# A change to a kernel

A Trainium2 kernel in Tile for eight cores. Each change is traced through the code before it is run; then its result is given, and at the end why.

## The inputs

From the reference program:

~~~python
D_MODEL = 2048
BATCH = 1
SEQ = 256
DEPTH = 1
MIX_WIDTH = D_MODEL
DA_WIDTH = MIX_WIDTH // 2
RW_WIDTH = MIX_WIDTH - DA_WIDTH
DA_HEADS = 8
DA_V_DIM = DA_WIDTH // DA_HEADS
DA_QK_DIM = DA_V_DIM // 2
RW_HEAD_SIZE = 64
RW_HEADS = RW_WIDTH // RW_HEAD_SIZE
RW_DECAY_LORA = 64
RW_A_LORA = 64
RW_GATE_LORA = 160
IN_COLS = 3 * DA_WIDTH + 3 * RW_WIDTH
Q_BLOCK = 128
N_GROUPS = 4
EXPERTS_PER_GROUP = 8
N_EXPERTS = N_GROUPS * EXPERTS_PER_GROUP
TOP_K_IN_GROUP = 2
D_EXPERT = 512
MOE_BLOCK = 128
NORM_EPS = 1e-6
LN_X_EPS = 64e-5
kernel_name = 'hybrid_diffattn_rwkv7_hmoe'
~~~

The reference program's inputs, by name, type and shape, before any split over the cores:

~~~text
x: bfloat16 [1, 256, 2048]
g_mix: bfloat16 [1, 2048]
w_in: bfloat16 [1, 2048, 6144]
w_out: bfloat16 [1, 2048, 2048]
da_lambda_q1: bfloat16 [1, 64]
da_lambda_k1: bfloat16 [1, 64]
da_lambda_q2: bfloat16 [1, 64]
da_lambda_k2: bfloat16 [1, 64]
da_subln_g: bfloat16 [1, 128]
rw_mu_x: bfloat16 [1, 3, 2048]
rw_mu_rkv: bfloat16 [1, 3, 1024]
rw_w0: bfloat16 [1, 1024]
rw_w1: bfloat16 [1, 2048, 64]
rw_w2: bfloat16 [1, 64, 1024]
rw_a0: bfloat16 [1, 1024]
rw_a1: bfloat16 [1, 2048, 64]
rw_a2: bfloat16 [1, 64, 1024]
rw_g1: bfloat16 [1, 2048, 160]
rw_g2: bfloat16 [1, 160, 1024]
rw_k_k: bfloat16 [1, 1024]
rw_k_a: bfloat16 [1, 1024]
rw_r_k: bfloat16 [1, 16, 64]
rw_ln_w: bfloat16 [1, 1024]
rw_ln_b: bfloat16 [1, 1024]
g_ffn: bfloat16 [1, 2048]
moe_w_group: bfloat16 [1, 2048, 4]
moe_b_group: bfloat16 [1, 4]
moe_w_expert: bfloat16 [1, 2048, 32]
moe_b_expert: bfloat16 [1, 4, 8]
moe_w_gate: bfloat16 [1, 32, 2048, 512]
moe_w_up: bfloat16 [1, 32, 2048, 512]
moe_w_down: bfloat16 [1, 32, 512, 2048]
g_final: bfloat16 [2048]
~~~

## The kernel

This version passes the check below. Parts that the changes do not touch are left out, as marked.

~~~python
import math
import numpy as np
import ml_dtypes
from concourse import mybir
import concourse.bass as bass
from concourse.masks import make_identity
from concourse.libnrt import PhysicalAddress, get_dma_mask_from_physical, logical_to_physical_core_id
BF = mybir.dt.bfloat16
F32 = mybir.dt.float32
F32R = mybir.dt.float32r
ALU = mybir.AluOpType
ACT = mybir.ActivationFunctionType
AX = mybir.AxisListType
GROUP = [list(range(8))]
DEPSYNC = mybir.DependencyInfo(mybir.DependencyClass.Sync, mybir.DependencyReason.DATA)
LAM_INIT = 0.8 - 0.6 * math.exp(0.0)
CH = 64
# ... lines 18 to 29 left out
        "moe_w_gate": (None, E, None, None), "moe_w_up": (None, E, None, None),
        "moe_w_down": (None, E, None, None),
    }
# ... lines 33 to 58 stand in the diff
    cb_np, al_np = _consts()
    cb_d = nc.inline_tensor(cb_np)
    al_d = nc.inline_tensor(al_np)
    pid = D.partition_id()
    K = 1024
    Q, R1, RING, WK = 0, 32 * K, 84 * K, 148 * K
    class Place:
        def __init__(self, pool, segs):
            self.pool, self.segs, self.named = pool, [list(x) for x in segs], {}
        def tile(self, shape, dt, name, offset=None):
            nb = (int(np.prod(shape[1:])) * (2 if dt == BF else 4) + 31) // 32 * 32
            if offset is None and name in self.named:
                offset = self.named[name]
            if offset is None:
                seg = next(x for x in self.segs if x[0] + nb <= x[1])
                offset = seg[0]
                seg[0] += nb
                self.named[name] = offset
            return self.pool.tile(list(shape), dt, name=name, offset=offset)
    with tc.sbuf_pool(name="keep", bufs=1) as kp, tc.sbuf_pool(name="arena", bufs=1) as ar:
# ... lines 79 to 81 left out
        wk = Place(ar, [(WK, WK + 38 * K)])
        def ps(shape=(128, 512), dt=F32, w="A"):
            n = int(np.prod(shape[1:]))
            full = pools[w].tile([128, 512 if dt == F32 else 1024], dt, tag="bank", name="bank")
            ap = full[0:shape[0], 0:n]
            if len(shape) == 3:
                ap = ap.rearrange("p (a b) -> p a b", a=shape[1])
            elif len(shape) == 4:
                ap = ap.rearrange("p (a b c) -> p a b c", a=shape[1], b=shape[2])
            return ap
        idb_t = kp.tile([128, 128], BF, name="idb_t")
        idf_t = kp.tile([128, 128], F32, name="idf_t")
        idb, idf = idb_t[:], idf_t[:]
        for t_ in (idb, idf):
            P.memset(t_, 0.0)
            make_identity(nc, t_, nomemset=True)
        xt = ep.tile([128, 2, 2048], BF, name="xt", offset=RING + 32 * K)
        for b in range(2):
            D.dma_start(out=xt[:, b], in_=ins["x"][0, b * 128:(b + 1) * 128, :])
        gm = wk.tile([128, 16], BF, name="gm")
        S.dma_start(out=gm[:], in_=ins["g_mix"][0].rearrange("(p k) -> p k", p=128))
        mux = wk.tile([128, 3, 16], BF, name="mux")
        S.dma_start(out=mux[:], in_=ins["rw_mu_x"][0].rearrange("m (p k) -> p m k", p=128))
        lr = ep.tile([128, 16 * 36], BF, name="lr", offset=RING + 40 * K)
        l_w = lr[:, 0:128].rearrange("p (k c) -> p k c", k=16)
        l_a = lr[:, 128:256].rearrange("p (k c) -> p k c", k=16)
        l_g = lr[:, 256:576].rearrange("p (k c) -> p k c", k=16)
# ... lines 109 to 114 stand in the diff
        win = {q: ep.tile([128, 16, 128], F32R, name=f"win{q}", offset=o) for q, o in ((3, R1 + 28 * K), (4, R1 + 36 * K), (5, R1 + 44 * K))}
        def load_win(q, ks=slice(0, 16)):
            return D.dma_start(out=wb[q][:, ks], in_=ins["w_in"][0].rearrange("(p k) c -> p k c", p=128)[:, ks, bass.ds(pid * 128 + 1024 * q, 128)])
        load_win(3)
        cb = kp.tile([128, cb_np.shape[1]], BF, name="cb")
        D.dma_start(out=cb[:], in_=cb_d[:, :])
        load_win(4)
        load_win(5)
        pr = wk.tile([16, 128], BF, name="pr")
        P.memset(pr[:], 0.0)
        def load_pr():
            P.dma_start(out=pr[0:3, :], in_=ins["rw_mu_rkv"][0])
            for i, n in enumerate(("rw_w0", "rw_a0", "rw_k_k", "rw_k_a", "rw_ln_w", "rw_ln_b")):
                P.dma_start(out=pr[3 + i:4 + i, :], in_=ins[n][0:1, :])
            P.dma_start(out=pr[9:10, :], in_=ins["rw_r_k"][0].rearrange("h n -> (h n)").rearrange("(o n) -> o n", o=1))
        load_pr()
        w2w = kp.tile([128, 128], BF, name="w2w")
        w2a = kp.tile([128, 128], BF, name="w2a")
        g2 = kp.tile([128, 2, 128], BF, name="g2")
        V.memset(w2w[:], 0.0)
        V.memset(w2a[:], 0.0)
        V.memset(g2[:], 0.0)
# ... lines 137 to 148 stand in the diff
        eps6, eps_ln, one_b, mhalf = eps_t[:, 0:1], eps_t[:, 1:2], eps_t[:, 3:4], eps_t[:, 4:5]
        ones_t = kp.tile([128, 128], F32, name="ones_t")
        V.memset(ones_t[:], 1.0)
        ones = ones_t[:]
        onesr_t = kp.tile([128, 128], F32R, name="onesr_t")
        V.tensor_copy(onesr_t[:], ones)
        onesr = onesr_t[:]
        onesb_t = kp.tile([128, 128], BF, name="onesb_t")
        V.memset(onesb_t[:], 1.0)
        onesb = onesb_t[:]
        hold = kp.tile([1, 8], BF, name="hold")
        iot_t = kp.tile([128, 64], F32, name="iot_t")
        P.iota(iot_t[:], pattern=[[1, 64]], base=0, channel_multiplier=0, allow_small_or_imprecise_dtypes=True)
# ... lines 162 to 165 left out
        pidv = V.partition_id()
# ... lines 167 to 176 left out
        for t_ in raws:
            V.memset(t_[:, 0:1], 0.0)
# ... lines 179 to 181 left out
        LW = ep.tile([128, 16, 128], F32R, name="LW", offset=R1 + 12 * K)
        zsrc = ep.tile([128, 16, 56], F32, name="zsrc", offset=R1 + 20 * K)
        P.memset(zsrc[:], 0.0)
        P.tensor_copy(LW[:, :, 72:128], zsrc[:])
# ... lines 186 to 192 stand in the diff
        vt = wk.tile([128, 2, 128], F32, name="vt")
        cfx = wk.tile([128, 3, 128], F32R, name="cfx")
        blk1, c1, c2 = cfx[:, 0], cfx[:, 1], cfx[:, 2]
# ... lines 196 to 198 left out
        ms.__enter__()
        gmf = wk.tile([128, 16], F32, name="gmf")
        V.tensor_copy(gmf[:], gm[:])
# ... lines 202 to 208 stand in the diff
        P.memset(wr[:], 0.0)
        grow = kp.tile([1, 512], BF, name="grow")
        brow = kp.tile([1, 40], BF, name="brow")
        P.memset(brow[:], -1e30)
        XT = ep.tile([128, 16, 256], F32R, name="XT", offset=Q)
        ssx = wk.tile([128, 2], F32, name="ssx")
        junk = ep.tile([128, 2048], BF, name="junk", offset=RING + 44 * K)
        XH = ep.tile([128, 16, 256], BF, name="XH", offset=Q + 16 * K)
        XL = ep.tile([128, 16, 256], BF, name="XL", offset=Q + 24 * K)
# ... lines 218 to 250 left out
        estk = estk_t[:]
        prb = ps((128, 256), w="D")
        T.matmul(prb, lhsT=ones, rhs=dg[:].rearrange("p b c -> p (b c)"), start=True, stop=True)
        rbc = kp.tile([128, 256], F32, name="rbc")
# ... lines 255 to 257 left out
        S.copy(rbc[:], prb)
# ... lines 259 to 262 left out
                S.activation(XH[:, kt], pts[k4][:, k, :], ACT.Copy, scale=gmf[:, kt:kt + 1])
        def low(k4):
            for k in range(4):
# ... lines 266 to 279 stand in the diff
        mm(pr0, win[3], 0, 8)
        pp1 = ps((128, 256))
        V.tensor_tensor(sc[:, 1:257], pl, rbc[:], op=ALU.mult)
        low(1)
        pz = ps((128, 256), w="D")
        T.matmul(pz, lhsT=c1, rhs=sc[:, 1:257], start=True, stop=False)
        T.matmul(pz, lhsT=c2, rhs=sc[:, 0:256], start=False, stop=True)
        mm(pr0, win[3], 8, 16)
        S.copy(win[5][:, 0:8], wb[5][:, 0:8])
        ppt = ps((128, 16), BF)
        T.transpose(ppt, pr[:], idb[0:16, 0:16])
        prm = kp.tile([128, 16], F32, name="prm")
# ... lines 292 to 295 left out
        omka = kp.tile([128, 1], F32, name="omka")
        V.tensor_scalar(omka[:], c_ka, -1.0, 1.0, op0=ALU.mult, op1=ALU.add)
        mm(pp1, win[4], 0, 16)
# ... lines 299 to 305 stand in the diff
        S.activation(ze[:], ze[:], ACT.Ln, bias=one_b)
        S.activation(zl[0:32, :], ze[0:32, :], ACT.Exp, scale=-1.0)
        S.activation(zl[64:96, :], ze[64:96, :], ACT.Exp, scale=-1.0)
        zl_done = V.tensor_scalar(zl[0:32, :], zl[0:32, :], 2.0, -1.0, op0=ALU.mult, op1=ALU.add)
        with tc.collective(replica_groups=GROUP, shared_outs=[zwa[:], zg[:]], sems=1) as cc:
            (recv,) = cc.sems
            inc = 0
            for dst, src in ((zwa[0:64, :], zl[0:8, :]), (zwa[64:128, :], zl[32:40, :]),
# ... lines 314 to 321 stand in the diff
        late.append((pr2[0:1, :], ins["da_subln_g"][0:1, :]))
# ... lines 323 to 330 stand in the diff
        late.append((grow[:, 256:512], ins["g_final"].rearrange("(o n) -> o n", o=1)))
        late.append((brow[:, 0:4], ins["moe_b_group"][0:1, :]))
        late.append((brow[:, 8:40], ins["moe_b_expert"][0].rearrange("g e -> (g e)").rearrange("(o n) -> o n", o=1)))
# ... lines 334 to 336 left out
        def stream(parts):
            for o, i in parts:
                dm = D.dma_start(out=o, in_=i)
                ahead = (4 if len(wdmas) < 40 else 4) if len(wdmas) < LATE else 6
                if len(wdmas) >= ahead:
                    tc.add_manual_dep(dm.ins, wdmas[-ahead].ins.name, DEPSYNC, reason="pace")
# ... lines 343 to 346 left out
        def load_piece(kind, e, off):
# ... lines 348 to 350 left out
            if kind != "d":
                src = ins["moe_w_gate" if kind == "g" else "moe_w_up"][0, e].rearrange("(k p) c -> p k c", p=128)
                stream([(w[:, 2 * q:2 * q + 2], src[:, 2 * q:2 * q + 2]) for q in range(8)])
            elif e % 2:
                parts = []
                for n in range(4):
                    for f in (e - 1, e):
                        src = ins["moe_w_down"][0, f].rearrange("(k p) c -> p k c", p=128)
# ... lines 359 to 362 left out
        for pr_ in range(2):
            order += [(k, e) for k in "gu" for e in (2 * pr_, 2 * pr_ + 1)]
            order += [("d", 2 * pr_), ("d", 2 * pr_ + 1)]
        slots = [RING + 16 * K * i for i in range(4)] + [Q, Q + 16 * K, R1 + 36 * K, WK, R1 + 20 * K] + [RING + 16 * K * i for i in range(3)]
# ... lines 367 to 371 left out
        def shifted(i, pp):
            raw = raws[i]
            V.tensor_tensor(raw[:, 1:257], pp, rbc[:], op=ALU.mult)
            df = wk.tile([128, 256], F32, name="df")
            V.tensor_tensor(df[:], raw[:, 0:256], raw[:, 1:257], op=ALU.subtract)
            o = wk.tile([128, 256], F32, name=f"rkv{i}")
            V.scalar_tensor_tensor(o[:], df[:], c_mu[i], raw[:, 1:257], op0=ALU.mult, op1=ALU.add)
# ... lines 379 to 384 stand in the diff
        m2off = [R1 + 22 * K]
        def wt(name, shape=(128, 256), dt=F32, at=None):
            nb = int(np.prod(shape[1:])) * (2 if dt == BF else 4)
            nb = (nb + 31) // 32 * 32
            o = moff[0] if at is None else at
            if at is None:
                moff[0] += nb
            return ep.tile(list(shape), dt, name=name, offset=o)
        def wt2(name, shape=(128, 256), dt=F32):
            nb = (int(np.prod(shape[1:])) * (2 if dt == BF else 4) + 31) // 32 * 32
            m2off[0] += nb
            return ep.tile(list(shape), dt, name=name, offset=m2off[0] - nb)
        da = {}
        def da_steps():
            for q in range(3):
                pq = ps((128, 256), w="D")
# ... lines 401 to 414 left out
            pvt = ps((128, 2, 128), w="D")
# ... lines 416 to 422 left out
            ppt2 = ps((128, 4), BF, w="D")
# ... lines 424 to 428 left out
            plm = ps((128, 1), w="D")
# ... lines 430 to 441 left out
                psc = ps((128, 2, 256), w="D")
# ... lines 443 to 460 left out
            def turn(qb):
                pt = ps((128, 2, 128), w="D")
# ... lines 463 to 486 left out
            po = ps((128, 256), w="D")
# ... lines 488 to 496 left out
            pos = ps((128, 256), w="D")
# ... lines 498 to 504 left out
            odh = wk.tile([128, 2, 256], BF, name="odh")
            S.copy(odh[:, 0], oda[:])
            yield
            V.tensor_tensor(odh[:, 1], oda[:], odh[:, 0], op=ALU.subtract)
# ... lines 509 to 519 stand in the diff
            for _ in range(n):
                next(steps, None)
# ... lines 522 to 526 left out
        T.matmul(pss, lhsT=blk1, rhs=sq[:], start=True, stop=True)
# ... lines 528 to 537 left out
        da_off = moff[0]
# ... lines 539 to 547 left out
        cl, ecl, encl = wt("cl"), wt("ecl"), wt("encl")
# ... lines 549 to 551 left out
        bv, k2 = wt("bv"), wt("k2")
        P.tensor_tensor(bv[:], kk[:], av[:], op=ALU.mult)
        V.tensor_scalar(k2[:], av[:], c_ka, omka[:], op0=ALU.mult, op1=ALU.add)
        P.tensor_tensor(k2[:], k2[:], k_[:], op=ALU.mult)
        S.activation(ecl[:], cl[:], ACT.Exp)
# ... lines 557 to 665 stand in the diff
                TTn[hf], TMn[hf] = TT, TM
                fill(1)
# ... lines 668 to 695 stand in the diff
        bnv, gt = wt2("bnv"), wt2("gt")
        V.scalar_tensor_tensor(bo[:], k2[:], c_rk, r_[:], op0=ALU.mult, op1=ALU.mult)
        Ss = [Sb] + [wt2(f"Ss{c}", (128, 64), F32R) for c in (1, 2)]
        Yt = wt2("Yt", (128, 4, 64))
        mn, vr, m2 = wt2("mn", (128, 4)), wt2("vr", (128, 4)), wt2("m2", (128, 4))
        yc, y2 = wt2("yc", (128, 4, 64)), wt2("y2", (128, 4, 64))
# ... lines 702 to 719 stand in the diff
        T.matmul(pbo, lhsT=blk1, rhs=bo[:], start=True, stop=True)
        pg = ps((128, 256))
        for q in range(2):
            T.matmul(pg, lhsT=g2f[:, q], rhs=zg[:, q], start=(q == 0), stop=(q == 1))
        S.copy(gt[:], pg)
        V.tensor_tensor(m2[:], mn[:], mn[:], op=ALU.mult)
        V.scalar_tensor_tensor(vr[:], m2[:], -1.0 / 64, vr[:], op0=ALU.mult, op1=ALU.add)
        V.tensor_scalar(vr[:], vr[:], 0.0, None, op0=ALU.max)
        V.scalar_tensor_tensor(yc[:], mn[:].unsqueeze(2).to_broadcast([128, 4, 64]), -1.0 / 64, Yt[:], op0=ALU.mult, op1=ALU.add)
        S.activation(vr[:], vr[:], ACT.Ln, bias=eps_ln, scale=1.0 / 64)
        V.tensor_tensor(bnv[:], pbo, v_[:], op=ALU.mult)
# ... lines 731 to 743 stand in the diff
                if h is not None and j != h:
                    continue
                n = 256 // len(phs[b])
                for i in range(8):
                    for hl in range(2):
                        T.matmul(p_, lhsT=src[:, i, hl], rhs=wo[:, i0 + i, n * j:n * j + n],
                                 start=(i0 == 0 and i == 0 and hl == 0), stop=(i0 == 8 and i == 7 and hl == 1))
# ... lines 751 to 757 stand in the diff
        orw2 = orw[:].rearrange("p (b t) -> p b t", b=2)
        for b in range(2):
# ... lines 760 to 772 stand in the diff
        out_proj(OD[:, :, :, 128:256], 0, 1)
        pgr = ps((128, 512))
        T.matmul(pgr, lhsT=onesb[0:1, :], rhs=grow[:], start=True, stop=True)
        gbc = kp.tile([128, 2, 256], F32, name="gbc")
        S.copy(gbc[:].rearrange("p a f -> p (a f)"), pgr)
        pbr = ps((128, 40))
        T.matmul(pbr, lhsT=onesb[0:1, :], rhs=brow[:], start=True, stop=True)
        bbc = kp.tile([128, 40], F32, name="bbc")
        S.copy(bbc[:], pbr)
        wrf = kp.tile([128, 2, 40], F32, name="wrf")
        for a in range(2):
            V.tensor_scalar(wrf[:, a], wr[:, a], da["prm2"][:, 1 + a:2 + a], None, op0=ALU.mult)
        hs = kp.tile([128, 2, 256], F32, name="hs")
        wk = Place(ar, [(WK + 16 * K, WK + 38 * K), (R1 + 18 * K, R1 + 20 * K)])
        HA_o, XE_o = R1, R1 + 8 * K
        def wt(name, shape=(128, 256), dt=F32):
            return wk.tile(list(shape), dt, name=name)
# ... lines 790 to 823 left out
        with tc.collective(replica_groups=GROUP, shared_outs=[LG[:], HA[:]], sems=2) as cc:
            r1, r2 = cc.sems
            i1 = cc.remote_dma_broadcast_einops(LG[:], lgs[:].rearrange("p b f -> p (b f)"), remote_sem=r1, repeat="R p f -> S p R f")
            i2 = cc.remote_dma_broadcast_einops(HA[:], hg[:].rearrange("p b f -> p (b f)"), remote_sem=r2, repeat="R p f -> S p R f")
            sent = P.tensor_copy(hold[0:1, 4:8], onesb[0:1, 0:4])
            tc.add_manual_dep(wdmas[56].ins, sent.ins.name, DEPSYNC, reason="the exchange first")
            cc.wait_inc(r1, i1, acquire=[LG[:]])
            cc.wait_inc(r2, i2, acquire=[HA[:]])
# ... lines 832 to 912 left out
        def pair_mm(pr_, ws, mid=None, p_=None, cs=slice(0, 512)):
# ... lines 914 to 927 left out
        def hid_mul(pr_, pu_, cs=slice(0, 512)):
            V.tensor_tensor(hss[pr_][:, cs], sg[:, cs], pu_[:, cs], op=ALU.mult)
        def turn_hidden(pr_, js=range(4)):
# ... lines 931 to 934 left out
        def down(DN, pr_, wd, two=False, after=None):
# ... lines 936 to 971 left out
        def count_passes():
            cmx, cgt = wt("cmx", (128, 1)), wt("cgt", (128, 5))
            pct = ps((128, 32))
            for b in range(2):
                for j in range(2):
                    T.matmul(pct, lhsT=onesb, rhs=oha[:, j, b], start=(b + j == 0), stop=(b + j == 2))
            V.tensor_reduce(cmx[:], pct, axis=AX.X, op=ALU.max)
            for q in range(5):
                V.tensor_scalar(cgt[:, q:q + 1], cmx[:], float(SLOT * (q + 1)), None, op0=ALU.is_gt)
            V.tensor_reduce(cmx[:], cgt[:], axis=AX.X, op=ALU.add)
# ... lines 982 to 986 left out
                V.tensor_scalar(Po[:, b, e], ioh[:], rk[:, b, e:e + 1], None, op0=ALU.is_equal)
        load_next(3)
# ... lines 989 to 1007 stand in the diff
        silu(pg0)
        oha = wt("oha", (128, 2, 2, 32), BF)
        for j in range(2):
            V.tensor_tensor(oha[:, j], itk[:, 0:32].unsqueeze(1).to_broadcast([128, 2, 32]), ix[:, :, j:j + 1].to_broadcast([128, 2, 32]), op=ALU.is_equal)
# ... lines 1012 to 1022 left out
        GA = wt("GA", (128, 8, 4))
        with tc.collective(replica_groups=GROUP, shared_outs=[GA[:]], sems=1) as cc:
            (recv,) = cc.sems
            inc = cc.remote_dma_broadcast_einops(GA[:], gi[:], remote_sem=recv, repeat="R p f -> S p R f")
            cc.wait_inc(recv, inc, acquire=[GA[:]])
# ... lines 1028 to 1049 left out
        pys = [ps((128, 256), w="D") for _ in range(2)]
# ... lines 1051 to 1054 left out
        with tc.If(passes > 0):
            MO = wk.tile([128, 8, 2, 256], BF, name="MO", offset=Q + 22 * K)
# ... lines 1057 to 1084 left out
            MR = wk.tile([128, 8, 512], BF, name="MR", offset=R1 + 44 * K)
            with tc.collective(replica_groups=GROUP, shared_outs=[MR[:]], sems=1) as cc:
                (recv,) = cc.sems
                inc = cc.remote_dma_broadcast_einops(MR[:], MO[:].rearrange("p s b f -> p s (b f)"), remote_sem=recv, rearrange="R p S f -> S p R f")
                cc.wait_inc(recv, inc, acquire=[MR[:]])
# ... lines 1090 to 1101 left out
        with tc.collective(replica_groups=GROUP, shared_outs=[f[:] for f in FAs], sems=2) as cc:
            for arm in tc.SwitchCoreId([ENG.Pool], n=128):
                rank = arm.logical % 8
                base = arm.logical - rank
                dst = logical_to_physical_core_id(base)
                pa = PhysicalAddress.from_phys(dst, node_id=arm.node_id_4)
                masks = [0xffff] + [get_dma_mask_from_physical(logical_to_physical_core_id(base + q), dst) for q in range(1, 8)]
                for b in range(2):
                    cc.remote_dma(FAs[b][:, rank], fin[:, b], remote_sem=cc.sems[b], pid=pa.pnc, routing_id=pa.rid, dma_engine_mask=masks[rank])
                if rank == 0:
                    for b in range(2):
                        cc.wait_inc(cc.sems[b], sum(bin(m).count("1") for m in masks), acquire=[FAs[b][:]])
        for b in range(2):
            FA = FAs[b]
# ... lines 1116 to 1118 left out
            for eng, r0, r1_ in ((V, 0, 3), (S, 6, 8), (V, 3, 6)):
                src = FA[:, r0:r1_, 0:128].bitcast(BF)
# ... lines 1121 to 1128 left out
~~~

## The check

Each version is built for the chip and then run in the instruction-level simulator with its race detector on. The run must end, and the outputs must be finite and agree with the reference within bounds. A version can fail by a data race, a semaphore race, a deadlock, NaN or inf, wrong values, a read of memory that it has not written, or a refusal by the build. The simulator fills memory that was never written with NaN and refuses most reads of bytes that still belong to an earlier tile. Tile gives a tile its slot at its first write; tiles of one tag take their slots in the order in which the code first writes them, while other ready work may be reordered; a deadlock over slots is found when the kernel is built.

## Change 1, to the kernel above

~~~diff
--- before.py
+++ after.py
@@ -33,26 +33,21 @@
 def _consts():
     p = np.arange(128)[:, None]
     f = np.arange(128)[None, :]
-    same = (p // 64) == (f // 64)
-    s, t = p % 64, f % 64
-    cols = [same & (s < t), same & (s <= t), same]
-    for b in (1, 2, 4, 8, 16, 32):
-        cols.append(same & (s // (2 * b) == t // (2 * b)) & ((t // b) % 2 == 1) & ((s // b) % 2 == 0))
-    cols.append(p < f)
+    s = p % 64
     c1 = np.zeros((128, 128), np.float32)
     c2 = np.zeros((128, 128), np.float32)
     for o, base in [(j, j) for j in range(8)] + [(32 + j, 8 + j) for j in range(8)] + [(64 + 10 * (j % 2) + j // 2, 16 + j) for j in range(20)]:
         c1[base, o] = 1
         c1[36 + base, o] = c1[72 + base, o] = -1
         c2[36 + base, o] = c2[72 + base, o] = 1
-    cols += [c1, c2]
+    tt = np.arange(64)[None, :]
+    dense = []
+    for b in (1, 2, 4, 8, 16, 32):
+        dense.append((s // (2 * b) == tt // (2 * b)) & ((tt // b) % 2 == 1) & ((s // b) % 2 == 0))
+    cols = [c1, c2] + dense
     cb = np.concatenate([c.astype(np.float32) for c in cols], axis=1).astype(ml_dtypes.bfloat16)
-    al = np.zeros((8, 128, 256), np.float32)
-    j = np.arange(256)[None, :]
-    for c in range(8):
-        d = (128 + np.arange(128)[:, None]) - j
-        al[c] = np.where(d >= 0, -(2.0 ** -(c + 1)) * d, -1e30)
-    return cb, al
+    slopes = np.repeat(-(2.0 ** -(np.arange(8, dtype=np.float32) + 1))[:, None], 128, axis=1)
+    return cb, slopes.astype(np.float32)
 def kernel(tc, ins, outs):
     nc = tc.nc
     V, S, P, T, D = nc.vector, nc.scalar, nc.gpsimd, nc.tensor, nc.sync
@@ -109,6 +104,7 @@
         S.dma_start(out=l_w, in_=ins["rw_w1"][0].rearrange("(p k) c -> p k c", p=128))
         S.dma_start(out=l_a, in_=ins["rw_a1"][0].rearrange("(p k) c -> p k c", p=128))
         S.dma_start(out=l_g, in_=ins["rw_g1"][0].rearrange("(p k) c -> p k c", p=128))
+        slp = wk.tile([128, 1], F32, name="slp")
         S.preload_act_table_set("natural_log_exp_and_others")
         WB = RING + 48 * K
         wb = {q: ep.tile([128, 16, 128], BF, name=f"wb{q}", offset={3: R1, 4: R1 + 4 * K, 5: R1 + 8 * K, 0: WB, 1: WB + 4 * K, 2: WB + 8 * K}[q]) for q in (3, 4, 5, 0, 1, 2)}
@@ -137,12 +133,10 @@
         D.dma_start(out=w2w[0:64, :], in_=ins["rw_w2"][0])
         D.dma_start(out=w2a[64:128, :], in_=ins["rw_a2"][0])
         D.dma_start(out=g2[0:80], in_=ins["rw_g2"][0].rearrange("(p two) c -> p two c", two=2))
+        D.dma_start(out=slp[:], in_=al_d[bass.ds(pid, 1)].rearrange("o p -> p o"))
         load_win(0)
         load_win(1, slice(0, 8))
-        m_su = cb[:, 0:128]
-        m_si = cb[:, 128:256]
-        m_lev = [cb[:, 384 + 128 * i:512 + 128 * i] for i in range(6)]
-        m_rank = cb[:, 1152:1280]
+        m_lev = [cb[:, 256 + 64 * i:320 + 64 * i] for i in range(6)]
         eps_t = kp.tile([128, 6], F32, name="eps_t")
         for i, v in enumerate((1e-6, 64e-5, 0.0, 1.0, -0.5)):
             V.memset(eps_t[:, i:i + 1], v)
@@ -186,7 +180,7 @@
         for j, (l, o, n) in enumerate(((l_w, 0, 8), (l_a, 8, 8), (l_g, 16, 20))):
             P.tensor_copy(LW[:, :, o:o + n], l)
             P.tensor_tensor(LW[:, :, 36 + o:36 + o + n], l, mux[:, j, :].unsqueeze(2).to_broadcast([128, 16, n]), op=ALU.mult)
-        AZ, RZ, BZ, KZ, VZ, YZ = (wk.tile([128, 4, 2, CH], dt, name=n) for n, dt in (("AZ", F32), ("RZ", F32), ("BZ", F32R), ("KZ", F32R), ("VZ", F32R), ("YZ", F32R)))
+        BD, KD, VD, YD = (wk.tile([128, 4, CH], F32R, name=n) for n in ("BD", "KD", "VD", "YD"))
         qz = wk.tile([128, 2, 256], F32, name="qz")
         kd = wk.tile([128, 256], F32, name="kd")
         vd = ep.tile([128, 256], F32, name="vd", offset=RING + 62 * K)
@@ -202,7 +196,6 @@
         pr2 = wk.tile([4, 128], BF, name="pr2")
         V.memset(pr2[:], 0.0)
         lamr = wk.tile([1, 4, 64], BF, name="lamr")
-        alib = wk.tile([128, 256], F32, name="alib")
         wo = kp.tile([128, 16, 256], BF, name="wo")
         xs = kp.tile([128, 2, 256], BF, name="xs")
         wr = kp.tile([128, 2, 40], BF, name="wr")
@@ -266,14 +259,15 @@
                 kt = 4 * k4 + k
                 V.scalar_tensor_tensor(XL[:, kt], pts[k4][:, k, :], gmf[:, kt:kt + 1], XH[:, kt], op0=ALU.mult, op1=ALU.subtract)
         low(0)
-        P.tensor_copy(cfx[:, 1:3].rearrange("p a f -> p (a f)"), cb[:, 1280:1536])
-        P.tensor_copy(cfx[:, 0], cb[:, 256:384])
+        P.tensor_copy(cfx[:, 1:3].rearrange("p a f -> p (a f)"), cb[:, 0:256])
+        P.memset(cfx[:, 0].bitcast(F32), 0.0)
+        for sl in (slice(0, 64), slice(64, 128)):
+            P.memset(cfx[sl, 0, sl].bitcast(F32), 1.0)
         P.tensor_copy(win[4][:], wb[4][:])
         P.tensor_copy(w2wf[:], w2w[:])
         P.tensor_copy(w2af[:], w2a[:])
         P.tensor_copy(g2f[:], g2[:])
-        for t_ in (BZ, KZ, VZ, AZ, RZ, qz, YZ):
-            P.memset(t_[:].bitcast(F32), 0.0)
+        P.memset(qz[:], 0.0)
         pr0 = ps((128, 256))
         pl = ps((128, 256))
         mm(pl, LW, 0, 16)
@@ -299,7 +293,7 @@
         zl = wk.tile([128, 256], F32R, name="zl")
         ze = ep.tile([128, 256], F32, name="ze", offset=RING + 61 * K)
         V.tensor_scalar(ze[:], pz, -40.0, None, op0=ALU.max)
-        V.tensor_scalar(ze[0:32, :], ze[0:32, :], 2.0, None, op0=ALU.mult)
+        zfirst = V.tensor_scalar(ze[0:32, :], ze[0:32, :], 2.0, None, op0=ALU.mult)
         low(2)
         S.activation(ze[:], ze[:], ACT.Exp, scale=-1.0)
         S.copy(zl[32:64, :], pz[32:64, :])
@@ -314,8 +308,21 @@
                              (zg[0:80, 0, :], zl[64:74, :]), (zg[0:80, 1, :], zl[74:84, :])):
                 inc += cc.remote_dma_broadcast_einops(dst, src, remote_sem=recv, repeat="R p f -> S (R p) f")
             sent = P.tensor_copy(hold[0:1, 0:4], onesb[0:1, 0:4])
+            m_rank = kp.tile([128, 128], BF, name="m_rank")[:]
+            P.memset(m_rank, 1.0)
+            P.affine_select(out=m_rank, in_=m_rank, compare_op=ALU.is_gt, fill=0.0, base=0, pattern=[[1, 128]], channel_multiplier=-1)
+            tri = wk.tile([128, 2, 64], BF, name="tri")
+            m_su, m_si = tri[:, 0], tri[:, 1]
+            for sl in (slice(0, 64), slice(64, 128)):
+                P.tensor_copy(m_su[sl], m_rank[sl, sl])
+                P.tensor_tensor(m_si[sl], m_rank[sl, sl], idb[sl, sl], op=ALU.add)
+            alib = wk.tile([128, 256], F32, name="alib")
+            P.iota(alib[:], pattern=[[-1, 256]], base=128, channel_multiplier=1, allow_small_or_imprecise_dtypes=True)
+            P.tensor_scalar(alib[:], alib[:], slp[:], None, op0=ALU.mult)
+            P.affine_select(out=alib[:], in_=alib[:], compare_op=ALU.is_ge, fill=-1e30, base=128, pattern=[[-1, 256]], channel_multiplier=1)
             cc.wait_inc(recv, inc, acquire=[zwa[:], zg[:]])
-        tc.add_manual_dep(load_win(1, slice(8, 16)).ins, sent.ins.name, DEPSYNC, reason="the broadcast first")
+        tc.add_manual_dep(load_win(1, slice(8, 13)).ins, zfirst.ins.name, DEPSYNC, reason="while the broadcast is made ready")
+        tc.add_manual_dep(load_win(1, slice(13, 16)).ins, sent.ins.name, DEPSYNC, reason="the broadcast first")
         load_win(2)
         D.dma_start(out=wo[:], in_=ins["w_out"][0].rearrange("(k p) c -> p k c", p=128))
         late = []
@@ -323,8 +330,6 @@
         late.append((pr2[1:3, :], ins["g_ffn"][0].rearrange("(a n) -> a n", a=2)))
         for i, n in enumerate(("da_lambda_q1", "da_lambda_k1", "da_lambda_q2", "da_lambda_k2")):
             late.append((lamr[:, i, :], ins[n][0:1, :]))
-        late.append((alib[:], al_d[bass.ds(pid, 1)].rearrange("o p f -> (o p) f")))
-        late.append((xs[:], ins["x"][0].rearrange("(b p) c -> p b c", p=128)[:, :, bass.ds(pid * 256, 256)]))
         late.append((wr[:, :, 0:4], ins["moe_w_group"][0].rearrange("(a p) g -> p a g", p=128)))
         late.append((wr[:, :, 8:40], ins["moe_w_expert"][0].rearrange("(a p) g -> p a g", p=128)))
         late.append((grow[:, 0:256], ins["g_ffn"][0:1, :]))
@@ -379,6 +384,7 @@
             return o
         S.copy(win[5][:, 8:16], wb[5][:, 8:16])
         k_ = shifted(1, pp1)
+        V.tensor_copy(xs[:], xt[:, :, bass.ds(pidv * 256, 256)])
         pp2 = ps((128, 256))
         mm(pp2, win[5], 0, 3)
         moff = [R1]
@@ -509,11 +515,12 @@
             da["odh"] = odh
             OD = ep.tile([128, 8, 2, 256], BF, name="OD", offset=R1 + 5 * K)
             da["OD"] = OD
-            with tc.collective(replica_groups=GROUP, shared_outs=[OD[:]], sems=1) as cc:
-                (recv,) = cc.sems
-                inc = cc.remote_dma_broadcast_einops(OD[:].rearrange("p r a f -> p r (a f)"), odh[:].rearrange("p a f -> p (a f)"),
-                                                     remote_sem=recv, repeat="R p f -> S p R f")
-                cc.wait_inc(recv, inc, acquire=[OD[:]])
+            OR = wk.tile([128, 2, 8, 2, 128], BF, name="OR")
+            da["OR"] = OR
+            da["cm"] = tc.collective(replica_groups=GROUP, shared_outs=[OD[:], OR[:]], sems=3)
+            da["cc"] = cc = da["cm"].__enter__()
+            da["inc"] = cc.remote_dma_broadcast_einops(OD[:].rearrange("p r a f -> p r (a f)"), odh[:].rearrange("p a f -> p (a f)"),
+                                                       remote_sem=cc.sems[2], repeat="R p f -> S p R f")
             yield
         steps = da_steps()
         def fill(n):
@@ -557,109 +564,100 @@
         S.activation(encl[:], cl[:], ACT.Exp, scale=-1.0)
         def c4(ap):
             return ap.rearrange("p (c s) -> p c s", c=4)
-        def f2(ap):
-            return ap.rearrange("p h s -> p (h s)")
         hsl = [slice(0, 64), slice(64, 128)]
+        def mm2(out, lhsT, rhs, start=True, stop=True):
+            for sl in hsl:
+                T.matmul(out[sl], lhsT=lhsT[sl], rhs=rhs[sl], start=start, stop=stop)
         AR = wt("AR", (128, 4, 2, CH), F32R)
         V.tensor_tensor(AR[:, :, 0], c4(kke[:]), c4(ecl[:]), op=ALU.mult)
-        for h, sl in enumerate(hsl):
-            V.tensor_tensor(BZ[sl, :, h, :], c4(bv[sl, :]), c4(encl[sl, :]), op=ALU.mult)
+        V.tensor_tensor(BD[:], c4(bv[:]), c4(encl[:]), op=ALU.mult)
         V.tensor_tensor(AR[:, :, 1], c4(r_[:]), c4(ecl[:]), op=ALU.mult)
-        for h, sl in enumerate(hsl):
-            P.tensor_tensor(KZ[sl, :, h, :], c4(k2[sl, :]), c4(encl[sl, :]), op=ALU.mult)
+        P.tensor_tensor(KD[:], c4(k2[:]), c4(encl[:]), op=ALU.mult)
         v_ = shifted(2, pp2)
         fill(6)
-        RBT, AKT, RKT = wt("RBT", (128, 4, 128), F32R), wt("AKT", (128, 4, 128), F32R), wt("RKT", (128, 4, 128), F32R)
+        RBT, AKT, RKT = wt("RBT", (128, 4, 64), F32R), wt("AKT", (128, 4, 64), F32R), wt("RKT", (128, 4, 64), F32R)
         pB, pK = ps((128, 4, 2, 64)), ps((128, 4, 2, 64))
         def products(zt, pp):
             for c in range(4):
-                T.matmul(pp[:, c].rearrange("p a t -> p (a t)"), lhsT=f2(zt[:, c]), rhs=AR[:, c].rearrange("p a t -> p (a t)"), start=True, stop=True)
-        products(BZ, pB)
-        def expand(eng, dst, src, mask, cs=slice(0, 4)):
-            n = cs.stop - cs.start
-            return eng.tensor_tensor(dst.rearrange("p c (h t) -> p c h t", h=2), src[:, cs].unsqueeze(2).to_broadcast([128, n, 2, 64]),
-                                     mask.rearrange("p (h t) -> p h t", h=2).unsqueeze(1).to_broadcast([128, n, 2, 64]), op=ALU.mult)
+                mm2(pp[:, c].rearrange("p a t -> p (a t)"), zt[:, c], AR[:, c].rearrange("p a t -> p (a t)"))
+        products(BD, pB)
+        def masked_by(eng, dst, src, mask):
+            eng.tensor_tensor(dst, src, mask.unsqueeze(1).to_broadcast([128, 4, 64]), op=ALU.mult)
         lev_off = moff[0]
         NTc = wt("NTc", (128, 4, 64))
-        ntl = [wt(f"ntl{i}", (128, 4, 128), F32R if i else F32) for i in range(6)]
-        expand(V, ntl[0][:], pB[:, :, 0], m_lev[0])
+        ntl = [wt(f"ntl{i}", (128, 4, 64), F32R) for i in range(6)]
+        masked_by(V, ntl[0][:], pB[:, :, 0], m_lev[0])
         S.copy(NTc[:], pB[:, :, 0])
-        expand(V, ntl[1][:], pB[:, :, 0], m_lev[1])
-        DG = wt("DG", (128, 4, 128), F32R, at=da_off)
+        masked_by(V, ntl[1][:], pB[:, :, 0], m_lev[1])
+        DG = wt("DG", (128, 4, 64), F32R, at=da_off)
         for i in range(2, 6):
-            expand(P, ntl[i][:], NTc, m_lev[i])
+            masked_by(P, ntl[i][:], NTc[:], m_lev[i])
         for c in range(4):
-            P.tensor_scalar(DG[:, c], idf, ecl[:, 64 * c + 63:64 * c + 64], None, op0=ALU.mult)
-        products(KZ, pK)
+            P.tensor_scalar(DG[:, c], estk, ecl[:, 64 * c + 63:64 * c + 64], None, op0=ALU.mult)
+        products(KD, pK)
         fill(4)
-        for h, sl in enumerate(hsl):
-            S.copy(VZ[sl, :, h, :], c4(v_[sl, :]))
-            S.copy(AZ[sl, :, h, :], AR[sl, :, 0])
-            S.copy(RZ[sl, :, h, :], AR[sl, :, 1])
-        idbc = idb.unsqueeze(1).to_broadcast([128, 2, 128])
+        S.copy(VD[:], c4(v_[:]))
+        idbc = estk.unsqueeze(1).to_broadcast([128, 2, 64])
         st = []
         for hf in range(2):
             cs = slice(2 * hf, 2 * hf + 2)
-            TT = wt(f"TT0_{hf}", (128, 2, 128), F32R)
+            TT = wt(f"TT0_{hf}", (128, 2, 64), F32R)
             V.tensor_tensor(TT[:], ntl[0][:, cs], idbc, op=ALU.add)
-            pt = ps((128, 2, 128))
+            pt = ps((128, 2, 64))
             for c in range(2):
-                T.transpose(pt[:, c], ntl[0][:, 2 * hf + c], idf)
-            TM = wt(f"TM0_{hf}", (128, 2, 128), F32R)
+                mm2(pt[:, c], ntl[0][:, 2 * hf + c], estk)
+            TM = wt(f"TM0_{hf}", (128, 2, 64), F32R)
             V.tensor_tensor(TM[:], pt, idbc, op=ALU.add)
             st.append([TT, TM])
-        WW = [wt(f"WW{hf}", (128, 2, 128), F32R) for hf in range(2)]
-        TTn = [wt(f"TT1_{hf}", (128, 2, 128), F32R) for hf in range(2)]
-        TMn = [wt(f"TM1_{hf}", (128, 2, 128), F32R) for hf in range(2)]
-        TTL = wt("TTL", (128, 4, 128), F32R, at=R1 + 14 * K)
-        BT, KT = wt("BT", (128, 4, 128), F32R), wt("KT", (128, 4, 128), F32R)
-        XX, Vt = wt("XX", (128, 4, 192), F32R), wt("Vt", (128, 4, 64), F32R, at=R1 + 2 * K)
+        WW = [wt(f"WW{hf}", (128, 2, 64), F32R) for hf in range(2)]
+        TTn = [wt(f"TT1_{hf}", (128, 2, 64), F32R) for hf in range(2)]
+        TMn = [wt(f"TM1_{hf}", (128, 2, 64), F32R) for hf in range(2)]
+        TTL = wt("TTL", (128, 4, 64), F32R)
+        BT, KT = wt("BT", (128, 4, 64), F32R), wt("KT", (128, 4, 64), F32R)
+        XX, Vt = wt("XX", (128, 4, 128), F32R), wt("Vt", (128, 4, 64), F32R, at=R1 + 2 * K)
         def side_dve(i):
             if i < 4:
                 pp, a, dst = ((pK, 0, AKT), (pB, 1, RBT), (pK, 1, RKT))[i - 1]
-                expand(V, dst[:], pp[:, :, a], m_si if a else m_su)
+                masked_by(V, dst[:], pp[:, :, a], m_si if a else m_su)
         def side(i):
             if i == 1:
                 pvt = ps((128, 4, 64))
                 for c in range(4):
-                    T.matmul(pvt[:, c], lhsT=f2(VZ[:, c]), rhs=estk, start=True, stop=True)
+                    mm2(pvt[:, c], VD[:, c], estk)
                 S.copy(Vt[:], pvt)
             elif i in (2, 3, 4):
-                src, dst = ((AZ, XX[:, :, 64:192]), (BZ, BT[:]), (KZ, KT[:]))[i - 2]
-                pt = ps((128, 4, 128))
+                src, dst = ((AR[:, :, 0], XX[:, :, 64:128]), (BD, BT[:]), (KD, KT[:]))[i - 2]
+                pt = ps((128, 4, 64))
                 for c in range(4):
-                    if src is AZ:
-                        T.transpose(pt[:, c], f2(src[:, c]), idf)
-                    else:
-                        T.matmul(pt[:, c], lhsT=f2(src[:, c]), rhs=DG[:, c], start=True, stop=True)
+                    mm2(pt[:, c], src[:, c], estk if i == 2 else DG[:, c])
                 S.copy(dst, pt)
             if i == 2:
                 pak = ps((128, 4, 64))
                 for c in range(4):
-                    T.matmul(pak[:, c], lhsT=AKT[:, c], rhs=Vt[:, c], start=True, stop=True)
+                    mm2(pak[:, c], AKT[:, c], Vt[:, c])
                 S.copy(XX[:, :, 0:64], pak)
         for i in range(1, 6):
             last = i == 5
             for hf in range(2):
-                pwm = ps((128, 2, 128))
+                pwm = ps((128, 2, 64))
                 for c in range(2):
-                    T.matmul(pwm[:, c], lhsT=ntl[i][:, 2 * hf + c], rhs=st[hf][1][:, c], start=True, stop=True)
+                    mm2(pwm[:, c], ntl[i][:, 2 * hf + c], st[hf][1][:, c])
                 V.tensor_tensor(WW[hf][:], pwm, idbc, op=ALU.add)
                 fill(1)
             side_dve(i)
             for hf in range(2):
                 TT, TM = st[hf]
                 W = WW[hf]
-                pt2 = ps((128, 2, 128))
+                pt2 = ps((128, 2, 64))
                 for c in range(2):
-                    T.matmul(pt2[:, c], lhsT=W[:, c], rhs=TT[:, c], start=True, stop=True)
+                    mm2(pt2[:, c], W[:, c], TT[:, c])
                 if last:
                     (S.copy if hf else V.tensor_copy)(TTL[:, 2 * hf:2 * hf + 2], pt2)
                     fill(1)
                     continue
-                pt1 = ps((128, 2, 128))
+                pt1 = ps((128, 2, 64))
                 for c in range(2):
-                    T.matmul(pt1[:, c], lhsT=TT[:, c], rhs=W[:, c], start=True, stop=True)
+                    mm2(pt1[:, c], TT[:, c], W[:, c])
                 S.copy(TMn[hf][:], pt1)
                 (S.copy if hf else V.tensor_copy)(TTn[hf][:], pt2)
                 st[hf] = [TTn[hf], TMn[hf]]
@@ -668,28 +666,28 @@
             side(i)
             if i == 2:
                 load_next(3)
-        CG, AH, Bc = wt2("CG", (128, 4, 192), F32R), wt2("AH", (128, 4, 256), F32R), wt2("Bc", (128, 4, 64))
+        CG, AH, Bc = wt2("CG", (128, 4, 128), F32R), wt2("AH", (128, 4, 128), F32R), wt2("Bc", (128, 4, 64))
         m2off[0] = R1 + 30 * K
         for c in range(4):
-            pcg = ps((128, 192))
-            T.matmul(pcg, lhsT=TTL[:, c], rhs=XX[:, c], start=True, stop=True)
+            pcg = ps((128, 128))
+            mm2(pcg, TTL[:, c], XX[:, c])
             (V.tensor_copy if c % 2 else S.copy)(CG[:, c], pcg)
             fill(1)
         Sb = wt("Sb", (128, 64), F32R, at=R1)
         for c in range(4):
             if c < 3:
                 pb = ps((128, 64))
-                T.matmul(pb, lhsT=KT[:, c], rhs=Vt[:, c], start=True, stop=False)
-                T.matmul(pb, lhsT=BT[:, c], rhs=CG[:, c, 0:64], start=False, stop=True)
+                mm2(pb, KT[:, c], Vt[:, c], stop=False)
+                mm2(pb, BT[:, c], CG[:, c, 0:64], start=False)
                 S.copy((Bc[:, c] if c else Sb[:]), pb)
             if c:
-                pah = ps((128, 2, 128))
+                pah = ps((128, 2, 64))
                 if c < 3:
-                    T.matmul(pah[:, 0], lhsT=CG[:, c, 64:192], rhs=BT[:, c], start=True, stop=True)
-                T.matmul(pah[:, 1], lhsT=CG[:, c, 64:192], rhs=RBT[:, c], start=True, stop=True)
+                    mm2(pah[:, 0], CG[:, c, 64:128], BT[:, c])
+                mm2(pah[:, 1], CG[:, c, 64:128], RBT[:, c])
                 if c < 3:
-                    V.tensor_tensor(AH[:, c, 0:128], pah[:, 0], DG[:, c], op=ALU.add)
-                V.tensor_tensor(AH[:, c, 128:256], pah[:, 1], f2(RZ[:, c]), op=ALU.add)
+                    V.tensor_tensor(AH[:, c, 0:64], pah[:, 0], DG[:, c], op=ALU.add)
+                V.tensor_tensor(AH[:, c, 64:128], pah[:, 1], AR[:, c, 1], op=ALU.add)
             fill(1)
         fill(100)
         bo = sq
@@ -702,18 +700,18 @@
         pys = []
         def y_first(c):
             py = ps((128, 64), w="A" if c < 2 else "D")
-            T.matmul(py, lhsT=RKT[:, c], rhs=Vt[:, c], start=True, stop=False)
-            T.matmul(py, lhsT=RBT[:, c], rhs=CG[:, c, 0:64], start=False, stop=(c == 0))
+            mm2(py, RKT[:, c], Vt[:, c], stop=False)
+            mm2(py, RBT[:, c], CG[:, c, 0:64], start=False, stop=(c == 0))
             pys.append(py)
         for c in range(1, 3):
             pS = ps((128, 64))
-            T.matmul(pS, lhsT=AH[:, c, 0:128], rhs=Ss[c - 1][:], start=True, stop=True)
+            mm2(pS, AH[:, c, 0:64], Ss[c - 1])
             V.tensor_tensor(Ss[c][:], pS, Bc[:, c], op=ALU.add)
             y_first(2 * c - 2)
             y_first(2 * c - 1)
         for c in range(4):
             if c:
-                T.matmul(pys[c], lhsT=AH[:, c, 128:256], rhs=Ss[c - 1][:], start=False, stop=True)
+                mm2(pys[c], AH[:, c, 64:128], Ss[c - 1], start=False)
             S.activation(Yt[:, c], pys[c], ACT.Copy, accum_out=mn[:, c:c + 1])
             S.activation(y2[:, c], pys[c], ACT.Square, accum_out=vr[:, c:c + 1])
         pbo = ps((128, 256))
@@ -731,13 +729,11 @@
         S.activation(vr[:], vr[:], ACT.Exp, scale=-0.5)
         V.tensor_scalar(bnv[:], bnv[:], c_lnb, None, op0=ALU.add)
         fill(3)
-        for h, sl in enumerate(hsl):
-            V.tensor_tensor(YZ[sl, :, h, :], yc[sl], vr[sl].unsqueeze(2).to_broadcast([64, 4, 64]), op=ALU.mult)
+        V.tensor_tensor(YD[:], yc[:], vr[:].unsqueeze(2).to_broadcast([128, 4, 64]), op=ALU.mult)
         def warm(n):
             pw_ = ps((128, 512))
             for _ in range(n):
                 T.matmul(pw_, lhsT=idb, rhs=wo[:, 0:2].rearrange("p a f -> p (a f)"), start=True, stop=True)
-        OD = da["OD"]
         phs = [[ps((128, 256), w="D")], [ps((128, 128), w="D"), ps((128, 128))]]
         def out_proj(src, i0, b, h=None):
             for j, p_ in enumerate(phs[b]):
@@ -751,7 +747,7 @@
         warm(7)
         pyc = ps((128, 4, 64))
         for c in range(4):
-            T.matmul(pyc[:, c], lhsT=f2(YZ[:, c]), rhs=estk, start=True, stop=True)
+            mm2(pyc[:, c], YD[:, c], estk)
         orw, orh = wt("orw", at=R1 + 14 * K), wt("orh", (128, 2, 2, 128), BF, at=R1 + 15 * K)
         V.scalar_tensor_tensor(orw[:], pyc.rearrange("p c s -> p (c s)"), c_lnw, bnv[:], op0=ALU.mult, op1=ALU.add)
         V.tensor_tensor(orw[:], orw[:], gt[:], op=ALU.mult)
@@ -760,13 +756,14 @@
             S.copy(orh[:, b, 0], orw2[:, b])
         for b in range(2):
             V.tensor_tensor(orh[:, b, 1], orw2[:, b], orh[:, b, 0], op=ALU.subtract)
-        OR = wt("OR", (128, 2, 8, 2, 128), BF, at=lev_off)
-        with tc.collective(replica_groups=GROUP, shared_outs=[OR[:]], sems=2) as cc:
-            incs = [cc.remote_dma_broadcast_einops(OR[:, b].rearrange("p r a f -> p r (a f)"), orh[:, b].rearrange("p a f -> p (a f)"),
-                                                   remote_sem=cc.sems[b], repeat="R p f -> S p R f") for b in range(2)]
-            sent = P.tensor_copy(hold[0:1, 0:4], onesb[0:1, 0:4])
-            for b in range(2):
-                cc.wait_inc(cc.sems[b], incs[b], acquire=[OR[:, b]])
+        OR, OD, cc = da["OR"], da["OD"], da["cc"]
+        incs = [cc.remote_dma_broadcast_einops(OR[:, b].rearrange("p r a f -> p r (a f)"), orh[:, b].rearrange("p a f -> p (a f)"),
+                                               remote_sem=cc.sems[b], repeat="R p f -> S p R f") for b in range(2)]
+        sent = P.tensor_copy(hold[0:1, 0:4], onesb[0:1, 0:4])
+        cc.wait_inc(cc.sems[2], da["inc"], acquire=[OD[:]])
+        for b in range(2):
+            cc.wait_inc(cc.sems[b], incs[b], acquire=[OR[:, b]])
+        da["cm"].__exit__(None, None, None)
         load_next(2)
         tc.add_manual_dep(wdmas[48].ins, sent.ins.name, DEPSYNC, reason="the exchange first")
         out_proj(OD[:, :, :, 0:128], 0, 0)
@@ -989,19 +986,23 @@
         DN = wk.tile([128, 2, 2048], BF, name="DN", offset=RING + 48 * K)
         DRs = []
         FAs = []
+        dx = {}
         def exchange(pr_):
-            DR = wk.tile([128, 8, 256], BF, name=f"DR{pr_}", offset=(Q if pr_ else WK))
-            DRs.append(DR)
             if pr_ == 0:
+                DRs.extend(wk.tile([128, 8, 256], BF, name=f"DR{i}", offset=(Q if i else WK)) for i in range(2))
                 FAs.extend(wk.tile([128, 8, 129], F32, name=f"FA{b}", offset=Q + 4 * K + 4128 * b) for b in range(2))
                 for f in FAs:
                     P.memset(f[:], 0.0)
                 last = P.tensor_copy(hold[0:1, 0:4], onesb[0:1, 0:4])
                 tc.add_manual_dep(last.ins, wdmas[-4].ins.name, DEPSYNC, reason="the weights first")
-            with tc.collective(replica_groups=GROUP, shared_outs=[DR[:]], sems=1) as cc:
-                (recv,) = cc.sems
-                inc = cc.remote_dma_broadcast_einops(DR[:], DN[:, pr_].rearrange("p (s f) -> p s f", s=8), remote_sem=recv, rearrange="R p S f -> S p R f")
-                cc.wait_inc(recv, inc, acquire=[DR[:]])
+                dx["cm"] = tc.collective(replica_groups=GROUP, shared_outs=[d_[:] for d_ in DRs], sems=2)
+                dx["cc"] = dx["cm"].__enter__()
+            cc = dx["cc"]
+            dx[pr_] = cc.remote_dma_broadcast_einops(DRs[pr_][:], DN[:, pr_].rearrange("p (s f) -> p s f", s=8), remote_sem=cc.sems[pr_], rearrange="R p S f -> S p R f")
+            if pr_ == 1:
+                for i in range(2):
+                    cc.wait_inc(cc.sems[i], dx[i], acquire=[DRs[i][:]])
+                dx["cm"].__exit__(None, None, None)
         def pair_w(k, pr_):
             return [wseq[k, 2 * pr_], wseq[k, 2 * pr_ + 1]]
         pg0 = pair_mm(0, pair_w("g", 0))
~~~

### Trace

**Step 1. The diff, in order.**
- `_consts`: `cb` becomes `c1`, `c2` (128 columns each) and six 64-column level masks, 640 columns. The second table becomes slopes [8,128].
- `slp` [128,1] F32 in `wk`, loaded on the sync queue. `m_lev[i]` is `cb[:, 256+64*i:320+64*i]`.
- `AZ, RZ, BZ, KZ, VZ, YZ` become dense `BD, KD, VD, YD` [128,4,64].
- `cfx[:,0]` is built by Pool memsets. `m_rank`, `tri` and `alib` are built on Pool inside the first collective.
- `load_win(1, 8:16)` is split at 13. `xs` is copied from `xt` by VectorE.
- The OD and OR exchanges share one collective with three semaphores; OR moves to `wk`.
- 128-wide block-diagonal products become `mm2` pairs on partitions 0:64 and 64:128.
- The two DR exchanges share one collective with two semaphores.

**Step 2. Constants.** `c1` is columns 0:128 and `c2` 128:256. `cfx[:, 1:3]` reads `cb[:, 0:256]`, and the order matches. Mask 0 is 256:320, mask 3 is 448:512, mask 5 is 576:640, exactly the end. For `m_rank`, the affine value is f − p, kept where it is > 0, so it is p < f as before. For rows 64:128, `m_rank[sl, sl]` gives s < t; adding the identity gives s ≤ t. Both match the old `m_su` and `m_si`.

**Step 3. The ALiBi table.** The iota gives 128 + p − j. It is multiplied by `slp` = −2^−(c+1), then filled with −1e30 where 128 + p − j < 0. At p=0, j=128 the value is 0 and kept; at j=129 it is filled. The old table had the same values. `slp` is written by `D.dma_start(out=slp[:], ...)` before its traced read: 128 fp32 values, one per partition. The scalar is [P,1], legal for Pool in SBUF. These operations come one after another on Pool with different partitions per core, but each core reads only its own partitions, except in `m_su[sl]`, which also stays on its own partitions. No stale cross-core read arises.

**Step 4. `blk1`.** Memset zero over [128,128], then ones in the two diagonal blocks. That is the old `same`. The second memset writes partitions 0:64 and then 64:128, so both heads are covered. The F32 bitcast writes only 0.0 and 1.0, exact in any rounding.

**Step 5. Are dense operands the same algebra?** For c=0, `products` gives out[0:64] = BD[0:64,0].T @ AR[0:64,0], K=64, M=64, N=128, and the same for 64:128. The result is [(h,s), (a,t)] without cross-head terms, as before. Four chunks of 128 fp32 fill one 2 KiB bank. `estk` was already a matmul operand with F32R `VZ`, and its [64,64] halves act as identities if it stacks two of them, as the old use `lhsT=f2(VZ), rhs=estk` requires. `idbc` is now [128,2,64], matching `TT` and `pt`. `DG` is `estk` scaled by the chunk's final decay: diagonal per head.
For the state, c=1: `AH[:,1,0:64]` is CG[64:128].T @ BT + DG, used as lhsT with `Ss[0]`. For c=3, only the 64:128 part of `AH` is written, and only that is read. `XX` columns 0:64 come from `pak` and 64:128 from AR's transpose, both in side(2); AKT was written in side_dve(1). `AR[:, c, 1]` replaces RZ. Shapes agree throughout.

**Step 6. PSUM accumulation.** In `mm2(pb, KT, Vt, stop=False)` each half opens its own group. Does the second half's first-matmul flag clear the first half's bits? The Trainium skill's PSUM page states that the zero region is bank × quadrants written. Half 0 covers quadrants 0 and 1, half 1 covers 2 and 3: disjoint. For `pys[c]` the same holds across the later `start=False`.

**Step 7. Row tiles in one bank.** Half 0 is row tile 0, half 1 row tile 64, both writing one bank. The vendor's wording on the same page forbids different row tiles in one bank at the same time, while the measured collision is on one bank × quadrant. Here the quadrants always differ, since output and input halves match. This stays a real risk if a checker counts by whole bank, though the measured collision, on one bank × quadrant, does not cover it. Whether the builder accepts an F32R product at output partition 64 is not stated by the Trainium skill; start partitions 0 and 64 are the allowed tile positions.

**Step 8. `xs` from `xt`.** `xt` occupies RING+32K to RING+40K. Weight piece 2 also takes RING+32K. Where the first pieces are loaded stands in omitted lines. If their DMAs are traced first, the question is whether the copy reads surrendered bytes; a release depends on all accessors, so such a write would wait for the VectorE copy. That copy needs no later sync DMA, so no visible cycle forms. The slice 256·pid up to 2048 is in bounds at pid 7, and the values equal the old DRAM slice.

**Step 9. Space.** In `wk`: six tiles of 2048 bytes leave, four of 1024 enter (−8192); OR adds 8192, `tri` 256, `slp` 32. Net +288 bytes against 38 KiB; the total cannot be formed. In R1 after `lev_off`: NTc 1K, ntl 6K, TT0/TM0 2K, WW 1K, TTn/TMn 2K, TTL 1K, BT/KT 2K, XX 2K = 17K, against 30K before. CG 2K, AH 2K, Bc 1K cover R1+22K to 27K, inside the old 8K. Whether they meet a live tile depends on `lev_off`, whose sum includes omitted lines.

**Step 10. The OD/OR collective.** The increments: OD to `sems[2]`, OR halves to `sems[0]` and `sems[1]`, each awaited with its own `inc`. No semaphore is shared. The acquire of OD precedes `out_proj(OD...)`. Removed wait: the earlier OD wait; nothing between reads OD. `fill(100)` exhausts the generator before `da["cc"]` is read. Every core sends OD before it waits, then OR, so no cycle shows. OR in `wk` is later overlapped by the new `Place`, whose tiles come after the OR sends and can wait for its readers.

**Step 11. The DR collective.** DR1 at Q to Q+4K is claimed at exchange(0). FAs from Q+4K on were already written there, so the Q piece was already spent at that point. `sems[0]` and `sems[1]` are separate. Both waits follow both sends. Where the calls stand relative to the GA collective is omitted.

**Step 12. Split load.** Slices 8:13 and 13:16 cover 8:16. `zfirst` runs on VectorE from `pz`, which needs only earlier loads; no cycle.

**Step 13. Weighing.** No certain fault appears. The riskiest access is the `mm2` pair writing one bank from two row tiles, closed by the disjoint quadrants in `out[sl]`. The `wk` space and the longer-open collectives remain partly unseen. The forecast is a pass.

Verdict before the run: it passes the check (chance of passing: 66 in 100).

### Result

The version passed the check.

## Why change 1 passed

A near version deadlocked:

~~~text
concourse.bass_interp.DeadlockException: Deadlock detected!
Tile TTL_696 (needed by I-1022, InstTensorCopy from kernel.py::647) is waiting for a slot of tag 'offset=47104 bytes=1024 bufs=1 align_bytes=32' of pool 'arena' (bufs=1); live tiles on the bytes of that tag's free slots: AR_576.
If tiles on the same bytes must be live at the same time, give one of them other bytes, for example with offset= or a larger ring window.
Core 0, ins I-1039, InstMatmult from kernel.py::562 deadlocked waiting for instruction I-1022, InstTensorCopy from kernel.py::647 to complete in instruction I-1039
[cut]
~~~

From that version to this one (the hunks that bear on the fault; 15 others are left out):

~~~diff
--- before.py
+++ after.py
@@ -605,5 +613,5 @@
         TTn = [wt(f"TT1_{hf}", (128, 2, 64), F32R) for hf in range(2)]
         TMn = [wt(f"TM1_{hf}", (128, 2, 64), F32R) for hf in range(2)]
-        TTL = wt("TTL", (128, 4, 64), F32R, at=R1 + 14 * K)
+        TTL = wt("TTL", (128, 4, 64), F32R)
         BT, KT = wt("BT", (128, 4, 64), F32R), wt("KT", (128, 4, 64), F32R)
         XX, Vt = wt("XX", (128, 4, 128), F32R), wt("Vt", (128, 4, 64), F32R, at=R1 + 2 * K)
~~~

The tightest place is the life of `AR`. The kernel before the change copied it early with `S.copy(AZ[sl, :, h, :], AR[sl, :, 0])` and the matching `RZ` line. `AR` was then free, and `TTL` with `at=R1 + 14 * K` could reuse its bytes.

The dense form drops both copies. `side(2)` reads `AR[:, :, 0]`, and `V.tensor_tensor(AH[:, c, 64:128], pah[:, 1], AR[:, c, 1], op=ALU.add)` reads it after `TTL`. That add needs `pah`, which needs `CG`, which comes from `mm2(pcg, TTL[:, c], XX[:, c])`.

In the near version `TTL` stood at R1 + 14K = 46 × 1024 = 47104. The message names that offset, 1024 bytes, and live tile `AR_576`. The copy I-1022 waits for `AR`'s release, while `AR`'s last readers wait for `TTL`. The stuck matmul I-1039 is likely the `pcg` product.

This version writes `TTL = wt("TTL", (128, 4, 64), F32R)`, so `moff` gives it fresh bytes. `orw` and `orh` still use R1 + 14K and 15K, but `orw` depends on `pyc`, downstream of every `AH` add.

The rule comes from the message: a tile's first write waits until live tiles on its bytes are released, so no reader of the old tile may depend on the new one.

The trace in hindsight. The forecast was right, but the deciding risk was not tested. Step 5 notes that "`AR[:, c, 1]` replaces RZ" and step 9 counts "TTL 1K"; neither compares `AR`'s longer life with `TTL`'s lost `at=`.

Step 3 is false in "which also stays on its own partitions". With cores counted from the start partition, `m_rank[64:128]` starts again at core 0, while core 4 wrote partitions 64 to 79. The producer's completion must be awaited. The simulator pass does not show this on a chip (not run).

Step 9's sums recount correctly: 17K against 30K, and +288 bytes. The pass settles its space doubt and step 7's builder doubt, but not step 7's chip behaviour. Steps 8, 9 and 11 rest partly on omitted lines.

To carry over. When a change removes copies and reads the original tile later, list every tile placed by a fixed offset on that original's bytes, and check that none of its remaining readers depends on the new tile.
